# A change to a kernel

A Trainium2 kernel in raw Bass. Each change is traced through the code before it is run; then its result is given, and at the end why.

## The inputs

From the reference program:

~~~python
D_MODEL = 2048
BATCH = 1
SEQ = 256
DEPTH = 2
HEAD_DIM = 64
A_Q_HEADS = D_MODEL // (2 * HEAD_DIM)
A_KV_HEADS = 2
A_WINDOW = 128
B_HEADS = D_MODEL // (2 * HEAD_DIM)
C_HEADS = D_MODEL // HEAD_DIM
C_PAIRS = ((128, 1), (512, 4), (2048, 16))
BLOCK = 128
D_FF = ((8 * D_MODEL // 3 + 255) // 256) * 256
N_EVEN = (DEPTH + 1) // 2
N_ODD = DEPTH // 2
EVEN_IN = (A_Q_HEADS + 2 * A_KV_HEADS + 3 * B_HEADS) * HEAD_DIM
EVEN_OUT = (A_Q_HEADS + B_HEADS) * HEAD_DIM
ODD_IN = 3 * C_HEADS * HEAD_DIM
ODD_OUT = C_HEADS * HEAD_DIM
RMS_EPS = 1e-6
kernel_name = 'hybrid_swa_sink_stickbreak_dilated'
_drawn_inputs = setup_inputs
def setup_inputs(seed: int = 0) -> dict:
    key = jax.random.key(seed)
    ks = jax.random.split(key, 15)
    def normal(k, shape, scale):
        return jax.random.normal(k, shape, jnp.float32) * scale
    out_scale = (2.0 * DEPTH) ** -0.5
    return {
        'x': normal(ks[0], (BATCH, SEQ, D_MODEL), 1.0),
        'attn_norm': 1.0 + normal(ks[1], (DEPTH, D_MODEL), 0.1),
        'ffn_norm': 1.0 + normal(ks[2], (DEPTH, D_MODEL), 0.1),
        'even_w_in': normal(ks[3], (N_EVEN, D_MODEL, EVEN_IN), D_MODEL ** -0.5),
        'even_q_norm': 1.0 + normal(ks[4], (N_EVEN, HEAD_DIM), 0.1),
        'even_k_norm': 1.0 + normal(ks[5], (N_EVEN, HEAD_DIM), 0.1),
        'even_sinks': normal(ks[6], (N_EVEN, A_Q_HEADS), 0.5),
        'even_w_out': normal(ks[7], (N_EVEN, EVEN_OUT, D_MODEL), EVEN_OUT ** -0.5 * out_scale),
        'odd_w_in': normal(ks[8], (N_ODD, D_MODEL, ODD_IN), D_MODEL ** -0.5),
        'odd_q_norm': 1.0 + normal(ks[9], (N_ODD, HEAD_DIM), 0.1),
        'odd_k_norm': 1.0 + normal(ks[10], (N_ODD, HEAD_DIM), 0.1),
        'odd_w_out': normal(ks[11], (N_ODD, ODD_OUT, D_MODEL), ODD_OUT ** -0.5 * out_scale),
        'ffn_w_gate': normal(ks[12], (DEPTH, D_MODEL, D_FF), D_MODEL ** -0.5),
        'ffn_w_up': normal(ks[13], (DEPTH, D_MODEL, D_FF), D_MODEL ** -0.5),
        'ffn_w_down': normal(ks[14], (DEPTH, D_FF, D_MODEL), D_FF ** -0.5 * out_scale),
    }
def setup_inputs(seed=0):
    import zlib
    import numpy as np
    out = dict(_drawn_inputs(seed))
    spreads = {}
    factors = {'even_q_norm': 6.21,
     'even_k_norm': 5.646,
     'even_sinks': 23.683,
     'odd_q_norm': 4.162,
     'odd_k_norm': 4.096}
    for name, (base, spread) in spreads.items():
        noise = np.random.default_rng([zlib.crc32(name.encode()), seed]).standard_normal(out[name].shape)
        drawn = base * np.exp(spread * noise) if base else spread * noise
        out[name] = __import__('jax').numpy.asarray(drawn.astype(out[name].dtype))
    for name, factor in factors.items():
        out[name] = (out[name] * factor).astype(out[name].dtype)
    return out
~~~

## The kernel

This version passes the check below. Parts that the changes do not touch are left out, as marked.

~~~python
from contextlib import ExitStack, contextmanager
import numpy as np
import concourse.bass as bass
from concourse import mybir
F32 = mybir.dt.float32
F32R = mybir.dt.float32r
ALU = mybir.AluOpType
ACT = mybir.ActivationFunctionType
AX_X = mybir.AxisListType.X
P = 128
HD = 64
GROUP = 8
NB = 512
# ... lines 14 to 17 left out
AHEAD = 3
EPS = 1e-6
# ... lines 20 to 28 stand in the diff
    def past(self, n):
        return self.i is not None or self.c >= n
    def value(self, more=0, unit=1):
        at = (self.c + more) * unit
        return at if self.i is None else self.i * (self.per * unit) + at
    def slot(self, ring, more=0):
        assert self.per % ring == 0
        return (self.c + more) % ring
    def turn(self, ring, more=0, plus=0, unit=1):
        at = ((self.c + more) // ring + plus) * unit
        return at if self.i is None else self.i * (self.per // ring * unit) + at
class Counts:
    def __init__(self):
        self.half = Count()
        self.chunk = Count()
        self.x = Count()
        self.xT = Count()
# ... lines 46 to 60 stand in the diff
            for v, k in every:
                v.i, v.per = (i, k) if k else (None, 0)
            yield i
            for (v, k), c in zip(every, start):
# ... lines 65 to 82 stand in the diff
    dist = np.concatenate([q - k, q + P - k, q - k], 1)
    in_a = (dist >= 0) & (dist < 128)
# ... lines 85 to 96 left out
        "slopes": np.tile(np.concatenate([2.0 ** (-8.0 * np.arange(1, n_a + 1) / n_a),
                                          2.0 ** (-8.0 * np.arange(1, n_c + 1) / n_c)]), (P, 1)),
# ... lines 99 to 102 left out
def decoder_kernel(nc, widths, x_in, attn_norm, ffn_norm, even_w_in, even_q_norm, even_k_norm, even_sinks,
                   even_w_out, odd_w_in, odd_q_norm, odd_k_norm, odd_w_out, w_gate, w_up, w_down,
                   consts, c_mask_in, out):
    _, SEQ, D = x_in.shape
    FF = w_gate.shape[2]
    MT = SEQ // P
    KT = D // P
    JB = D // NB
    FB = FF // NB
    FK = FF // P
    NA = even_sinks.shape[1]
    NC = D // HD
    CG = NC // GROUP
    assert MT == 2 and KT == 16 and JB == 4 and NA == 2 * GROUP and FF % NB == 0
    AQ, AK = NA * HD, 2 * HD
    OFF, at = {}, 0
# ... lines 119 to 125 left out
    with ExitStack() as ctx:
        def sb(name, shape, dt, stack=ctx):
            return stack.enter_context(nc.sbuf_tensor(name, shape, dt))
        def sem(name):
            return ctx.enter_context(nc.semaphore(name))
# ... lines 131 to 137 left out
        with ExitStack() as s1:
            stage_hi = sb("stage_hi", [P, 4, SEQ], F32R, s1)
            stage_lo = sb("stage_lo", [P, 4, SEQ], F32R, s1)
            hT = sb("hT", [P, FK, SEQ], F32, s1)
            silu_g = sb("silu_g", [P, MT, NB], F32, s1)
            hid = sb("hid", [P, MT, NB], F32, s1)
        oT_hi = sb("oT_hi", [P, KT, SEQ], F32R)
        oT_lo = sb("oT_lo", [P, KT, SEQ], F32R)
        q_nat = sb("q_nat", [P, MT, NB], F32)
        k_nat = sb("k_nat", [P, MT, NB], F32)
        v_nat = sb("v_nat", [P, MT, NB], F32)
# ... lines 149 to 155 stand in the diff
        c = {n: sb(n, [P, w], F32) for n, w in widths.items()}
        ident = c["ident"]
        gains = sb("gains", [P, 2 * 2 * KT], F32)
        qk_gain = sb("qk_gain", [P, 4], F32)
        sinks = sb("sinks", [P, NA], F32)
# ... lines 161 to 165 left out
        smax = sb("smax", [P, 2, 2], F32)
        nmax = sb("nmax", [P, 2, 2], F32)
        den = sb("den", [P, 2, 2], F32)
# ... lines 169 to 175 stand in the diff
        big_loaded = sem("big_loaded")
        x_loaded = [sem(f"x_loaded{j}") for j in range(JB)]
# ... lines 178 to 194 left out
        normed = sem("normed")
        qkT_done = sem("qkT_done")
# ... lines 197 to 209 stand in the diff
        hT_ready = sem("hT_ready")
        shi_ready = sem("shi_ready")
        slo_ready = sem("slo_ready")
        abs_ready = sem("abs_ready")
        exp_ready = sem("exp_ready")
# ... lines 215 to 217 left out
        dist_added = sem("dist_added")
        max_made = sem("max_made")
        den_made = sem("den_made")
        rden_made = sem("rden_made")
        sp_made = sem("sp_made")
# ... lines 223 to 226 left out
        def xT_banks(j, pair):
            return (work[0:2], work[2:4], acc[0:2])[j % 2 if pair is None else pair]
# ... lines 229 to 234 stand in the diff
                    eng.wait_ge(free, taken.value())
        def walk(eng, e):
            n = Counts()
            e.n = n
            norm_a = e.norm_a
# ... lines 240 to 245 left out
            def xT(gain, j, needs=None, pair=None):
                e.xT(gain, j, needs, pair)
                n.xT.c += 1
            def norm_b(t):
                e.norm_b(t)
                n.norm.c += 1
# ... lines 252 to 265 stand in the diff
                    half(src=src, kts=(2 * k, 2 * k + 1), acc_set=acc_set, start=k == 0, stop=k == 7,
                         needs=(xT_ready, x0 + k // 2 + 1) if first else None, added=added)
                    if extra:
                        extra(k)
# ... lines 270 to 275 left out
            def rms(step):
                if 0 <= step < JB:
                    e.squares(step)
# ... lines 279 to 301 stand in the diff
                x0 = n.x.c
# ... lines 303 to 309 stand in the diff
            def feed_forward(layer):
                x0 = n.x.c
# ... lines 312 to 386 left out
            def layer0(t):
                if t == 0:
                    norm_a(q_nat)
                if t == 2:
                    norm_b(q_nat)
# ... lines 392 to 418 stand in the diff
            block(1, extra=lambda k: layer0(16 + k))
            evacuate(k_nat, 1)
            block(0, extra=lambda k: layer0(24 + k))
            block(1, extra=lambda k: layer0(32 + k))
            evacuate(q_nat, 1)
            block(0, extra=lambda k: layer0(40 + k))
# ... lines 425 to 431 stand in the diff
                if k == 0:
                    down_residual(3, 1)
# ... lines 434 to 441 left out
            evacuate(k_nat, 1)
            block(0, extra=lambda k: norm_a(k_nat) if k == 1 else norm_b(k_nat) if k == 3 else None)
# ... lines 444 to 455 stand in the diff
                        norm_b(q_nat)
# ... lines 457 to 470 stand in the diff
            out_projection(3, "soft", NA + (CG - 1) * GROUP)
            feed_forward(1)
        def nothing(*args, **named):
# ... lines 474 to 485 stand in the diff
        block = ctx.enter_context(nc.Block())
        @block.sync
        def _(sp):
            n = Counts()
            def chunk(src, tiles=None):
                if n.chunk.past(RAW):
                    sp.wait_ge(lo_ready, n.chunk.value(1 - RAW, unit=2))
# ... lines 493 to 502 left out
            def out_projection(w):
                for which in (range(3), [3]):
                    for j in range(JB):
                        columns(w, slice(j * NB, (j + 1) * NB), which)
# ... lines 507 to 519 left out
            for j in range(JB):
# ... lines 521 to 523 left out
                if j == 0:
                    sp.dma_start(ident[:, :], consts[:, OFF["ident"]:OFF["ident"] + P]).then_inc(gain_loaded, 16)
# ... lines 526 to 528 left out
            for name in BIG:
                sp.dma_start(c[name][:, :], consts[:, OFF[name]:OFF[name] + widths[name]]).then_inc(big_loaded, 16)
            columns(even_w_in[0], slice(0, NB), range(2, KT // 4))
            for first in [NB] + [BQ + t * AQ + g * NB for g in range(2) for t in range(3)]:
# ... lines 533 to 539 stand in the diff
                    columns(odd_w_in[0], bass.ds(g * NB + t * D, NB))
            out_projection(odd_w_out[0])
            feed_forward(1)
            for j in range(JB):
                for m in range(MT):
                    sp.wait_ge(result_ready, j * MT + m + 1)
                    sp.dma_start(out[0, m * P:(m + 1) * P, j * NB:(j + 1) * NB],
                                 x[:, m, j * NB:(j + 1) * NB]).then_inc(stored, 16)
# ... lines 548 to 563 left out
                pool.tensor_tensor(rstd[:, :], msq[:, :], c["half"][:, 0:MT], ALU.pow).then_inc(rstd_ready, 1)
# ... lines 565 to 567 left out
                pool.tensor_tensor(hrstd[:, 0:w], hsum[:, 0:w], c["half"][:, 0:w], ALU.pow).then_inc(hrstd_ready, 1)
# ... lines 569 to 571 left out
        def _(act):
# ... lines 573 to 582 left out
            def begin():
# ... lines 584 to 587 left out
                act.activation(gains[:, :], work[3][:, 0:4 * KT], ACT.Copy).then_inc(gains_ready, 1)
                act.wait_ge(gains_ready, 1)
            def evacuate(dst, acc_set):
                n = e.n
# ... lines 592 to 598 stand in the diff
                    last = act.activation(dst[:, m, :], acc[2 * acc_set + m][:, :], ACT.Copy, scale=rstd[:, m:m + 1])
                last.then_inc(acc_free[acc_set], 1)
            def evacuate_kv(acc_set):
# ... lines 602 to 633 left out
            def qkT(src, dst, gain):
                act.wait_ge(qkT_done, e.n.qkT.value(1))
                if e.n.qkT.c == 0 and e.n.qkT.i is None:
                    act.wait_ge(qgain_made, 1)
                banks = work[2:4] if dst is kT else work[0:2]
                if src is k_dup:
                    banks = banks[0:1]
                scale = {PLAIN_Q: HD ** -0.5, PLAIN_K: 1.0}[gain] if gain < 0 else qk_gain[:, gain:gain + 1]
                for b, bank in enumerate(banks):
# ... lines 643 to 683 stand in the diff
                act.wait_ge(rstd_ready, n.rms.value())
                if n.sets[1].past(1):
                    act.wait_ge(acc_free[1], n.sets[1].value())
                for m in range(MT):
                    last = act.activation(silu_g[:, m, :], acc[2 * acc_set + m][:, :], ACT.Silu,
                                          scale=rstd[:, m:m + 1])
                last.then_inc(acc_free[acc_set], 1)
            def hidden(j):
# ... lines 692 to 696 left out
            def stage(kt, t):
                n = e.n
                act.wait_ge(hT_ready, n.hT.value())
                if n.kt.past(4):
                    act.wait_ge(half_used, n.half.value(-4))
# ... lines 702 to 708 stand in the diff
        def _(dve):
            def split(more):
# ... lines 711 to 741 left out
            def norm_a(t):
# ... lines 743 to 747 left out
                dve.tensor_tensor(sqv, v, v, ALU.mult).then_inc(sq_made, 1)
                dve.wait_ge(sq_made, k)
                dve.tensor_reduce(hsum[:, 0:w], sqv, AX_X, ALU.add).then_inc(hsum_made, 1)
                dve.wait_ge(hsum_made, k)
                dve.tensor_scalar(hsum[:, 0:w], hsum[:, 0:w], 1.0 / HD, EPS, ALU.mult, ALU.add).then_inc(hsum_ready, 1)
            def norm_b(t):
                v = heads_view(t)
                w = v.shape[1]
# ... lines 756 to 816 stand in the diff
                dve.wait_ge(sumsq_ready, n.rms.value(unit=JB))
                for m in range(MT):
# ... lines 819 to 848 left out
            def up(acc_set):
# ... lines 850 to 852 left out
                if n.hT.past(1):
                    dve.wait_ge(hT_done, n.hT.value())
# ... lines 855 to 859 left out
            def stage(kt, t):
                dve.wait_ge(shi_ready, e.n.kt.value(1))
# ... lines 862 to 868 stand in the diff
        def _(pe):
            def begin():
                pe.wait_ge(gain_loaded, 16 * 3)
                pe.transpose(work[3][:, 0:4 * KT], s_buf[0:4 * KT, 0, 0:P],
                             ident[0:4 * KT, 0:4 * KT]).then_inc(gainT_done, 1)
# ... lines 874 to 911 left out
            def four_by_two(src, banks, tiles=4):
                for t in range(tiles):
                    for m in range(MT):
                        at = (t % 2) * SEQ + m * P
                        last = pe.transpose(banks[t // 2][:, at:at + P], src(m, t), ident[:, :])
                return last
            def xT(gain, j, needs, pair):
# ... lines 919 to 927 left out
                four_by_two(lambda m, t: x[:, m, (4 * j + t) * P:(4 * j + t + 1) * P],
                            xT_banks(j, pair)).then_inc(xT_done, 1)
            def qkT(src, dst, gain):
                n = e.n
                if gain < 0:
# ... lines 933 to 1005 stand in the diff
def kernel(**inputs):
# ... lines 1007 to 1013 left out
    for name, a in [(name, inputs[name]) for name in _INS] + [('consts', consts), ('c_mask', c_mask)]:
        a = _np.ascontiguousarray(a)
        arrays[f"in_{name}_dram"] = a
        args.append(nc.dram_tensor(f"in_{name}_dram", a.shape, _mybir.dt.from_np(a.dtype), kind="ExternalInput").ap())
    args.append(nc.dram_tensor("out_0_dram", inputs['x'].shape, _mybir.dt.float32, kind="ExternalOutput").ap())
# ... lines 1019 to 1021 left out
~~~

## The check

Each version is built for the chip and then run in the instruction-level simulator with its race detector on. The run must end, and the outputs must be finite and agree with the reference within bounds. A version can fail by a data race, a semaphore race, a deadlock, NaN or inf, wrong values, a read of memory that it has not written, or a refusal by the build. The simulator fills memory that was never written with NaN and refuses most reads of bytes that still belong to an earlier tile.

## Change 1, to the kernel above

~~~diff
--- before.py
+++ after.py
@@ -20,9 +20,11 @@
 NEG = -1e30
 PLAIN_Q, PLAIN_K = -1, -2
 S384 = 3 * P
-SLOTS24 = ([1, 3, 5, 7, 10, 12, 15, 17], 2, 4)
-SLOTS18 = ([0, 2, 4, 6, 8, 10, 12, 13], 2, 4)
-SLOTS16 = ([0, 2, 4, 5, 7, 9, 11, 12], 2, 3)
+PAIRS = GROUP // 2
+FOUR = (0, 1, 2, 3)
+GROUPS_A = ((4, 7, 10, 13, 16, 19, 22, 25, 28, 31, 34), (0, 1, 2, 3, None, 4, 5, 6, 7))
+FIRST_B = ((38, 41, 44, 47, 50, 53), FOUR)
+SLOTS24 = ((1, 5, 9, 13, 17, 21), FOUR)
 class Count:
     def __init__(self):
         self.c, self.per, self.i = 0, 0, None
@@ -46,15 +48,14 @@
         self.rms = Count()
         self.norm = Count()
         self.qkT = Count()
-        self.head = Count()
-        self.oT = Count()
+        self.pair = Count()
         self.hT = Count()
         self.kt = Count()
         self.sets = [Count(), Count()]
     @contextmanager
     def loop(self, eng, rounds, sets=(0, 0), **per):
-        known = {"half": self.half, "chunk": self.chunk, "norm": self.norm, "qkT": self.qkT, "head": self.head,
-                 "oT": self.oT, "hT": self.hT, "kt": self.kt}
+        known = {"half": self.half, "chunk": self.chunk, "norm": self.norm, "qkT": self.qkT, "pair": self.pair,
+                 "hT": self.hT, "kt": self.kt}
         every = [(v, per.get(k, 0)) for k, v in known.items()] + list(zip(self.sets, sets))
         start = [v.c for v, _ in every]
         with eng.Fori(0, rounds) as i:
@@ -65,18 +66,16 @@
                 assert v.c == c + k, (v.c, c, k)
                 v.i, v.c, v.per = None, c + rounds * k, 0
 def steps_at(slots, k):
-    qk, mid, last = slots
+    at, pairs = slots
     out = []
-    for h in range(GROUP):
-        if qk[h] + last == k:
-            out.append(("pv", h))
-    for h in range(GROUP):
-        if qk[h] + mid == k:
-            out.append(("mid", h))
-    for h in range(GROUP):
-        if qk[h] == k:
-            out.append(("qk", h))
-    return out
+    for i, t in enumerate(at):
+        qk, mid, pv = (pairs[v] if 0 <= v < len(pairs) else None for v in (i, i - 1, i - 2))
+        gone = sum(v is not None for v in pairs[:max(i - 2, 0)])
+        if t == k:
+            out += [("mid", mid, gone), ("pv", pv, gone), ("qk", qk, gone)]
+        if t + 1 == k:
+            out += [("scale", qk, gone), ("evac", pv, gone)]
+    return [step for step in out if step[1] is not None]
 def make_constants(n_a, n_c):
     q = np.arange(P)[:, None]
     k = np.arange(P)[None, :]
@@ -149,7 +148,6 @@
         qT = sb("qT", [P, 4, SEQ], F32)
         kT = sb("kT", [P, 4, SEQ], F32)
         sq = sb("sq", [P, MT, NB], F32)
-        o_nat = sb("o_nat", [P, MT, NB], F32)
         s_buf = sb("s_buf", [P, 2, S384], F32)
         p_buf = sb("p_buf", [P, 2, S384], F32)
         t_buf = sb("t_buf", [P, 2, S384], F32)
@@ -169,7 +167,8 @@
         sink_e = sb("sink_e", [P, 2, 2], F32)
         rden = sb("rden", [P, 2, 2], F32)
         acc = [ctx.enter_context(nc.psum_tensor(f"acc{i}", [P, NB], F32)) for i in range(4)]
-        work = [ctx.enter_context(nc.psum_tensor(f"work{i}", [P, NB], F32)) for i in range(4)]
+        work_all = ctx.enter_context(nc.psum_tensor("work", [P, 4, NB], F32))
+        work = [work_all[:, i, :] for i in range(4)]
         down_bank = [work[0:2], acc[0:2], work[2:4], acc[2:4]]
         raw_loaded = [sem(f"raw_loaded{i}") for i in range(RAW)]
         const_loaded = sem("const_loaded")
@@ -197,13 +196,12 @@
         qkT_ready = sem("qkT_ready")
         s_done = sem("s_done")
         s_ready = sem("s_ready")
+        p_made = sem("p_made")
         mid_done = sem("mid_done")
         pt_ready = sem("pt_ready")
         log_ready = sem("log_ready")
         mid_ready = sem("mid_ready")
         o_done = sem("o_done")
-        o_ready = sem("o_ready")
-        oT_done = sem("oT_done")
         ohi_ready = sem("ohi_ready")
         oT_ready = sem("oT_ready")
         hT_done = sem("hT_done")
@@ -229,6 +227,14 @@
         def heads_view(t):
             return t.rearrange("p m (h d) -> p (m h) d", d=HD)
         k_dup = k_nat[:, 0, :].rearrange("p (m n) -> p m n", m=MT)
+        def score_banks(j, kind):
+            b0 = 0 if kind == "soft" else 2 * (j % 2)
+            return work_all[:, b0:b0 + 2, 0:S384]
+        def out_banks(j, kind):
+            b0 = 2 if kind == "soft" else 2 * (j % 2)
+            return work_all[:, b0:b0 + 2, S384:NB]
+        def both(t):
+            return t.unsqueeze(1).broadcast_to([P, 2, S384])
         def taken_out(eng, n):
             for free, taken in zip(acc_free, n.sets):
                 if taken.past(1):
@@ -252,14 +258,11 @@
             def qkT(src, dst, gain):
                 e.qkT(src, dst, gain)
                 n.qkT.c += 1
-            def oT(kt0, later=0):
-                e.oT(kt0, later)
-                n.oT.c += 1
-            def attend(slots, k, kind, layer_c=None, kv=None):
-                for what, h in steps_at(slots, k):
-                    e.attend(what, h, kind, layer_c, kv)
-                if k == slots[0][-1] + slots[2]:
-                    n.head.c += GROUP
+            def attend(slots, k, kind, kt0, layer_c=None, kv=None):
+                for what, j, gone in steps_at(slots, k):
+                    e.attend(what, j, gone, kind, kt0, layer_c, kv)
+                if k == slots[0][-1] + 1:
+                    n.pair.c += sum(v is not None for v in slots[1])
             def block(acc_set, src=(xT_hi, xT_lo), extra=None, first=False, added=None):
                 x0 = n.xT.c // JB * JB if n.xT.c % JB else n.xT.c - JB
                 for k in range(8):
@@ -279,23 +282,19 @@
                 if step == JB:
                     e.rms()
                     n.rms.c += 1
-            def out_projection(gain, kind, layer_c, first_oT=None):
+            def out_projection(gain, kind, layer_c):
                 src = (oT_hi, oT_lo)
-                o0 = n.oT.c // CG * CG
+                p0 = n.pair.c // (KT) * KT
                 last = KT // 2 - 2
                 k = 0
                 for j in range(JB):
                     for cc in range(last):
                         half(src=src, kts=(2 * cc, 2 * cc + 1), acc_set=j % 2, start=cc == 0, stop=cc == last - 1,
-                             needs=(oT_ready, o0 + cc // 2 + 1))
-                        if k == 0 and first_oT is not None:
+                             needs=(oT_ready, p0 + 2 * cc + 2))
+                        if k == 0 and kind == "stick":
                             qkT(q_nat, qT, PLAIN_Q)
                             qkT(k_nat, kT, PLAIN_K)
-                        attend(SLOTS24, k, kind, layer_c)
-                        if k == 1 and first_oT is not None:
-                            oT(first_oT)
-                        if k == 22:
-                            oT(3 * 4)
+                        attend(SLOTS24, k, kind, 3 * 4, layer_c)
                         k += 1
                     e.partial(acc[2 * (j % 2):2 * (j % 2) + 2], j)
                     n.sets[j % 2].c += 1
@@ -303,7 +302,7 @@
                 for j in range(JB):
                     for cc in (last, last + 1):
                         half(src=src, kts=(2 * cc, 2 * cc + 1), acc_set=j % 2, start=cc == last,
-                             stop=cc == last + 1, needs=(oT_ready, o0 + 4), added=x0 + j - 1 if j >= 2 else None)
+                             stop=cc == last + 1, needs=(oT_ready, p0 + 2 * cc + 2), added=x0 + j - 1 if j >= 2 else None)
                     residual(acc[2 * (j % 2):2 * (j % 2) + 2])
                     if j >= 1:
                         xT(gain, j - 1, x0 + j)
@@ -392,27 +391,21 @@
                 if t == 3:
                     qkT(k_dup, kT, 1)
                     qkT(q_nat, qT, 0)
-                if 4 <= t < 20:
-                    attend(SLOTS16, t - 4, "soft", 0, 0)
+                attend(GROUPS_A, t, "soft", 0, 0, 0)
                 if t == 9:
                     norm_a(q_nat)
                 if t == 11:
                     norm_b(q_nat)
-                if t == 20:
+                if t == 16:
                     qkT(q_nat, qT, 0)
+                if t == 17:
                     evacuate(q_nat, 0)
-                    oT(0, later=2)
-                if 21 <= t < 37:
-                    attend(SLOTS16, t - 21, "soft", GROUP, 1)
                 if t == 36:
                     evacuate(v_nat, 0)
                 if t == 37:
                     qkT(q_nat, qT, PLAIN_Q)
                     qkT(k_nat, kT, PLAIN_K)
-                if t >= 38:
-                    attend(SLOTS18, t - 38, "stick")
-                if t == 38:
-                    oT(4)
+                attend(FIRST_B, t, "stick", 8)
             block(1, extra=layer0)
             evacuate(q_nat, 1)
             block(0, extra=lambda k: layer0(8 + k))
@@ -425,7 +418,7 @@
             evacuate(k_nat, 0)
             block(1, extra=lambda k: layer0(48 + k))
             evacuate(v_nat, 1)
-            out_projection(2, "stick", None, first_oT=8)
+            out_projection(2, "stick", None)
             feed_forward(0)
             x0 = n.x.c
             def with_queries(k):
@@ -444,12 +437,12 @@
             evacuate(v_nat, 0)
             qkT(q_nat, qT, 2)
             qkT(k_nat, kT, 3)
-            with n.loop(eng, CG - 1, half=24, norm=2, qkT=2, head=GROUP, oT=1, sets=(2, 1)) as g:
+            with n.loop(eng, CG - 1, half=24, norm=2, qkT=2, pair=PAIRS, sets=(2, 1)) as g:
                 slope0 = g * GROUP + NA
-                block(0, extra=lambda k: attend(SLOTS24, k, "soft", slope0))
+                block(0, extra=lambda k: attend(SLOTS24, k, "soft", g * 4, slope0))
                 evacuate(q_nat, 0)
                 def c2(k):
-                    attend(SLOTS24, k + 8, "soft", slope0)
+                    attend(SLOTS24, k + 8, "soft", g * 4, slope0)
                     if k == 1:
                         norm_a(q_nat)
                     if k == 3:
@@ -457,14 +450,13 @@
                 block(1, extra=c2)
                 evacuate(k_nat, 1)
                 def c3(k):
-                    attend(SLOTS24, k + 16, "soft", slope0)
+                    attend(SLOTS24, k + 16, "soft", g * 4, slope0)
                     if k == 1:
                         norm_a(k_nat)
                     if k == 3:
                         norm_b(k_nat)
-                    if k == 6:
+                    if k == 5:
                         qkT(q_nat, qT, 2)
-                        oT(g * 4, later=1)
                 block(0, extra=c3)
                 evacuate(v_nat, 0)
                 qkT(k_nat, kT, 3)
@@ -474,12 +466,12 @@
             return None
         class Steps:
             def __init__(self, begin=nothing, first_split=nothing, half=nothing, evacuate=nothing,
-                         evacuate_kv=nothing, xT=nothing, norm_a=nothing, norm_b=nothing, qkT=nothing, oT=nothing,
+                         evacuate_kv=nothing, xT=nothing, norm_a=nothing, norm_b=nothing, qkT=nothing,
                          attend=nothing, partial=nothing, residual=nothing, down_residual=nothing,
                          squares=nothing, rms=nothing, gate=nothing, up=nothing, hidden=nothing, stage=nothing):
                 self.n, self.begin, self.first_split = None, begin, first_split
                 self.half, self.evacuate, self.evacuate_kv, self.xT = half, evacuate, evacuate_kv, xT
-                self.norm_a, self.norm_b, self.qkT, self.oT, self.attend = norm_a, norm_b, qkT, oT, attend
+                self.norm_a, self.norm_b, self.qkT, self.attend = norm_a, norm_b, qkT, attend
                 self.partial, self.residual, self.down_residual = partial, residual, down_residual
                 self.squares, self.rms = squares, rms
                 self.gate, self.up, self.hidden, self.stage = gate, up, hidden, stage
@@ -533,7 +525,7 @@
                 columns(even_w_in[0], slice(first, first + NB))
             out_projection(even_w_out[0])
             feed_forward(0)
-            sp.wait_ge(s_ready, 2 * GROUP)
+            sp.wait_ge(s_ready, 2 * PAIRS)
             sp.dma_start(c["a_mask"][:, :], c_mask_in).then_inc(mask_loaded, 16)
             with n.loop(sp, CG, chunk=12) as g:
                 for t in range(3):
@@ -592,7 +584,7 @@
                 act.wait_ge(half_used, n.half.value())
                 act.wait_ge(rstd_ready, n.rms.value())
                 if dst is v_nat:
-                    act.wait_ge(o_done, n.head.value())
+                    act.wait_ge(o_done, n.pair.value())
                 elif n.qkT.past(1):
                     act.wait_ge(qkT_done, n.qkT.value())
                 for m in range(MT):
@@ -643,41 +635,44 @@
                     last = act.activation(dst[:, 2 * b:2 * b + 2, :].rearrange("p a b -> p (a b)"), bank[:, :],
                                           ACT.Copy, scale=scale)
                 last.then_inc(qkT_ready, 1)
-            def oT(kt0, later):
-                act.wait_ge(oT_done, e.n.oT.value(1))
-                for b in range(2):
-                    last = act.activation(oT_hi[:, bass.ds(kt0 + 2 * b, 2), :].rearrange("p a b -> p (a b)"),
-                                          work[2 + b][:, :], ACT.Copy)
-                last.then_inc(ohi_ready, 1)
-            def attend(what, h, kind, slope, kv):
-                n, b = e.n, h % 2
-                head = n.head.value(h + 1)
+            def attend(what, j, gone, kind, kt0, slope, kv):
+                n = e.n
+                pair = n.pair.value(j + 1)
+                before = n.pair.value(j) if n.pair.past(1) or j else None
+                if what == "evac":
+                    act.wait_ge(o_done, pair)
+                    dst = oT_hi[:, bass.ds(kt0 + j, 1), :].rearrange("p a (m q) -> p (a m) q", m=MT)
+                    act.activation(dst, out_banks(j, kind), ACT.Copy).then_inc(ohi_ready, 1)
+                if (what, kind) == ("mid", "soft"):
+                    act.wait_ge(mid_done, pair)
+                    if before is not None:
+                        act.wait_ge(o_done, before)
+                    act.activation(t_buf[:, :, :], work_all[:, 2:4, 0:S384], ACT.Copy).then_inc(pt_ready, 1)
+                if (what, kind) == ("mid", "stick"):
+                    act.wait_ge(s_ready, pair)
+                    act.wait_ge(o_done, before)
+                    act.activation(p_buf[:, :, :], s_buf[:, :, :], ACT.Exp).then_inc(pt_ready, 1)
                 if (what, kind) == ("qk", "soft"):
-                    act.wait_ge(s_ready, head)
-                    for m, (lo, hi) in enumerate(((0, P), (P, S384))):
-                        last = act.activation(p_buf[:, b, lo:hi], s_buf[:, b, lo:hi], ACT.Exp,
-                                              bias=nmax[:, b, m:m + 1], accum_out=den[:, b, m:m + 1])
-                    if kv is not None:
-                        last = act.activation(sink_e[:, b, :], nmax[:, b, :], ACT.Exp,
-                                              bias=sinks[:, slope + h:slope + h + 1])
-                    last.then_inc(mid_ready, 1)
-                if (what, kind) == ("mid", "soft"):
-                    act.wait_ge(mid_done, head)
-                    if n.head.past(2) or h >= 2:
-                        act.wait_ge(o_done, n.head.value(h - 1))
-                    act.activation(t_buf[:, b, :], work[2 + b][:, 0:S384], ACT.Copy).then_inc(pt_ready, 1)
+                    act.wait_ge(s_ready, pair)
+                    if before is not None:
+                        act.wait_ge(mid_done, before)
+                    for b in range(2):
+                        for m, (lo, hi) in enumerate(((0, P), (P, S384))):
+                            last = act.activation(p_buf[:, b, lo:hi], s_buf[:, b, lo:hi], ACT.Exp,
+                                                  bias=nmax[:, b, m:m + 1], accum_out=den[:, b, m:m + 1])
+                        if kv is not None:
+                            at = slope + 2 * j + b
+                            last = act.activation(sink_e[:, b, :], nmax[:, b, :], ACT.Exp, bias=sinks[:, at:at + 1])
+                    last.then_inc(p_made, 1)
                 if (what, kind) == ("qk", "stick"):
-                    act.wait_ge(s_done, head)
-                    k = head - NA
-                    act.activation(s_buf[:, b, :], work[h % 4][:, 0:S384], ACT.Abs).then_inc(abs_ready, 1)
+                    act.wait_ge(s_done, pair)
+                    act.wait_ge(pt_ready, before)
+                    k = pair - NA // 2
+                    act.activation(s_buf[:, :, :], score_banks(j, kind), ACT.Abs).then_inc(abs_ready, 1)
                     act.wait_ge(abs_ready, k)
-                    act.activation(s_buf[:, b, :], s_buf[:, b, :], ACT.Exp, scale=-1.0).then_inc(exp_ready, 1)
+                    act.activation(s_buf[:, :, :], s_buf[:, :, :], ACT.Exp, scale=-1.0).then_inc(exp_ready, 1)
                     act.wait_ge(exp_ready, k)
-                    act.activation(s_buf[:, b, :], s_buf[:, b, :], ACT.Ln, bias=1.0).then_inc(log_ready, 1)
-                if (what, kind) == ("mid", "stick"):
-                    act.wait_ge(s_ready, head)
-                    act.wait_ge(o_done, n.head.value(h - 1))
-                    act.activation(p_buf[:, b, :], s_buf[:, b, :], ACT.Exp).then_inc(pt_ready, 1)
+                    act.activation(s_buf[:, :, :], s_buf[:, :, :], ACT.Ln, bias=1.0).then_inc(log_ready, 1)
             def gate(acc_set):
                 n = e.n
                 act.wait_ge(half_used, n.half.value())
@@ -702,7 +697,7 @@
                 act.activation(stage_hi[:, t, :], hT[:, bass.ds(kt, 1), :].rearrange("p a b -> p (a b)"),
                                ACT.Copy).then_inc(shi_ready, 1)
             e = Steps(begin=begin, first_split=split, half=lambda **w: split(AHEAD), evacuate=evacuate,
-                      evacuate_kv=evacuate_kv, xT=xT_high, squares=squares, qkT=qkT, oT=oT, attend=attend,
+                      evacuate_kv=evacuate_kv, xT=xT_high, squares=squares, qkT=qkT, attend=attend,
                       gate=gate, hidden=hidden, stage=stage)
             walk(act, e)
         @block.vector
@@ -756,61 +751,70 @@
                 dve.wait_ge(hrstd_ready, e.n.norm.value(1))
                 dve.tensor_tensor(v, v, hrstd[:, 0:w].unsqueeze(2).broadcast_to([P, w, HD]),
                                   ALU.mult).then_inc(normed, 1)
-            def oT(kt0, later):
-                dve.wait_ge(ohi_ready, e.n.oT.value(1))
-                for b in range(2):
-                    at = bass.ds(kt0 + 2 * b, 2)
-                    last = dve.tensor_tensor(oT_lo[:, at, :].rearrange("p a b -> p (a b)"), work[2 + b][:, :],
-                                             oT_hi[:, at, :].rearrange("p a b -> p (a b)").bitcast(F32), ALU.subtract)
-                last.then_inc(oT_ready, 1)
-            def attend(what, h, kind, slope, kv):
-                n, b = e.n, h % 2
-                head = n.head.value(h + 1)
+            def attend(what, j, gone, kind, kt0, slope, kv):
+                n = e.n
+                pair = n.pair.value(j + 1)
+                soft = pair if kv is not None else pair - NA // 2
+                if what == "evac":
+                    dve.wait_ge(ohi_ready, pair)
+                    at = bass.ds(kt0 + j, 1)
+                    halves = "p a (m q) -> p (a m) q"
+                    dve.tensor_tensor(oT_lo[:, at, :].rearrange(halves, m=MT), out_banks(j, kind),
+                                      oT_hi[:, at, :].rearrange(halves, m=MT).bitcast(F32),
+                                      ALU.subtract).then_inc(oT_ready, 1)
+                if (what, kind) == ("mid", "stick"):
+                    dve.wait_ge(mid_done, pair)
+                    dve.tensor_tensor(s_buf[:, :, :], score_banks(j, kind), both(c["b_mask"][:, :]),
+                                      ALU.add).then_inc(s_ready, 1)
                 if (what, kind) == ("qk", "soft"):
-                    at = bass.ds(slope + h, 1)
-                    if kv == 0 and h == 0:
+                    if kv == 0 and j == 0:
                         dve.wait_ge(big_loaded, 16 * len(BIG))
-                    dve.wait_ge(s_done, head)
-                    dve.scalar_tensor_tensor(out=s_buf[:, b, :], in0=c["minus_dist"][:, :], scalar=c["slopes"][:, at],
-                                             in1=work[b][:, 0:S384], op0=ALU.mult, op1=ALU.add).then_inc(dist_added, 1)
-                    soft = head if kv is not None else head - NA
+                    dve.wait_ge(s_done, pair)
+                    for b in range(2):
+                        at = bass.ds(slope + 2 * j + b, 1)
+                        last = dve.scalar_tensor_tensor(out=s_buf[:, b, :], in0=c["minus_dist"][:, :],
+                                                        scalar=c["slopes"][:, at], in1=work[b][:, 0:S384],
+                                                        op0=ALU.mult, op1=ALU.add)
+                    last.then_inc(dist_added, 1)
                     if kv is None:
                         dve.wait_ge(mask_loaded, 16)
                     dve.wait_ge(dist_added, soft)
                     dve.nop(nofuse=True)
-                    for m, (lo, hi) in enumerate(((0, P), (P, S384))):
-                        last = dve.tensor_tensor_reduce(s_buf[:, b, lo:hi], s_buf[:, b, lo:hi], c["a_mask"][:, lo:hi],
-                                                        1.0, -3e38, ALU.add, ALU.max, smax[:, b, m:m + 1])
+                    for b in range(2):
+                        for m, (lo, hi) in enumerate(((0, P), (P, S384))):
+                            last = dve.tensor_tensor_reduce(s_buf[:, b, lo:hi], s_buf[:, b, lo:hi],
+                                                            c["a_mask"][:, lo:hi], 1.0, -3e38, ALU.add, ALU.max,
+                                                            smax[:, b, m:m + 1])
                     last.then_inc(max_made, 1)
                     dve.wait_ge(max_made, soft)
-                    floor = -3e38 if kv is None else sinks[:, slope + h:slope + h + 1]
-                    dve.tensor_scalar(nmax[:, b, :], smax[:, b, :], floor, -1.0, ALU.max, ALU.mult).then_inc(s_ready, 1)
+                    if kv is None:
+                        last = dve.tensor_scalar(nmax[:, :, :], smax[:, :, :], -1.0, None, ALU.mult)
+                    else:
+                        for b in range(2):
+                            at = slope + 2 * j + b
+                            last = dve.tensor_scalar(nmax[:, b, :], smax[:, b, :], sinks[:, at:at + 1], -1.0,
+                                                     ALU.max, ALU.mult)
+                    last.then_inc(s_ready, 1)
+                if (what, kind) == ("scale", "soft"):
+                    dve.wait_ge(p_made, soft)
+                    if kv is not None:
+                        dve.tensor_tensor(den[:, :, :], den[:, :, :], sink_e[:, :, :], ALU.add).then_inc(den_made, 1)
+                        dve.wait_ge(den_made, pair)
+                    dve.reciprocal(rden[:, :, :], den[:, :, :]).then_inc(rden_made, 1)
+                    dve.wait_ge(rden_made, soft)
+                    for b in range(2):
+                        for m, (lo, hi) in enumerate(((0, P), (P, S384))):
+                            last = dve.tensor_scalar(p_buf[:, b, lo:hi], p_buf[:, b, lo:hi], rden[:, b, m:m + 1],
+                                                     None, ALU.mult)
+                    last.then_inc(mid_ready, 1)
                 if (what, kind) == ("qk", "stick"):
-                    dve.wait_ge(log_ready, head - NA)
-                    dve.scalar_tensor_tensor(out=t_buf[:, b, :], in0=work[h % 4][:, 0:S384], scalar=0.0,
-                                             in1=s_buf[:, b, :], op0=ALU.max, op1=ALU.add).then_inc(sp_made, 1)
-                    dve.wait_ge(sp_made, head - NA)
-                    dve.tensor_tensor(t_buf[:, b, :], t_buf[:, b, :], c["b_keep"][:, :],
+                    stick = pair - NA // 2
+                    dve.wait_ge(log_ready, stick)
+                    dve.scalar_tensor_tensor(out=t_buf[:, :, :], in0=score_banks(j, kind), scalar=0.0,
+                                             in1=s_buf[:, :, :], op0=ALU.max, op1=ALU.add).then_inc(sp_made, 1)
+                    dve.wait_ge(sp_made, stick)
+                    dve.tensor_tensor(t_buf[:, :, :], t_buf[:, :, :], both(c["b_keep"][:, :]),
                                       ALU.mult).then_inc(mid_ready, 1)
-                if (what, kind) == ("mid", "stick"):
-                    dve.wait_ge(mid_done, head)
-                    dve.tensor_tensor(s_buf[:, b, :], work[h % 4][:, 0:S384], c["b_mask"][:, :],
-                                      ALU.add).then_inc(s_ready, 1)
-                if what == "pv":
-                    dve.wait_ge(o_done, head)
-                    o = o_nat[:, :, h * HD:(h + 1) * HD]
-                    bank = work[2 + b] if kind == "soft" else work[h % 4]
-                    src = bank[:, S384:NB].rearrange("p (m d) -> p m d", m=MT)
-                if (what, kind) == ("pv", "soft"):
-                    if kv is not None:
-                        dve.tensor_tensor(den[:, b, :], den[:, b, :], sink_e[:, b, :], ALU.add).then_inc(den_made, 1)
-                        dve.wait_ge(den_made, head)
-                    dve.reciprocal(rden[:, b, :], den[:, b, :]).then_inc(rden_made, 1)
-                    dve.wait_ge(rden_made, head if kv is not None else head - NA)
-                    dve.tensor_tensor(o, src, rden[:, b, :].unsqueeze(2).broadcast_to([P, MT, HD]),
-                                      ALU.mult).then_inc(o_ready, 1)
-                if (what, kind) == ("pv", "stick"):
-                    dve.tensor_copy(o, src).then_inc(o_ready, 1)
             def partial(banks, j):
                 n = e.n
                 dve.wait_ge(half_used, n.half.value())
@@ -862,7 +866,7 @@
                 dve.tensor_tensor(stage_lo[:, t, :], hT[:, bass.ds(kt, 1), :].rearrange("p a b -> p (a b)"),
                                   stage_hi[:, t, :].bitcast(F32), ALU.subtract).then_inc(slo_ready, 1)
             e = Steps(first_split=first_split, half=lambda **w: split(AHEAD - 1), evacuate_kv=evacuate_kv, xT=xT_low,
-                      rms=rms, norm_a=norm_a, norm_b=norm_b, oT=oT, attend=attend, partial=partial,
+                      rms=rms, norm_a=norm_a, norm_b=norm_b, attend=attend, partial=partial,
                       residual=residual, down_residual=down_residual, up=up, stage=stage)
             walk(dve, e)
         @block.tensor
@@ -933,73 +937,73 @@
                     taken_out(pe, n)
                 else:
                     pe.wait_ge(normed, n.norm.value())
-                if n.head.past(1):
-                    pe.wait_ge(o_ready, n.head.value())
-                if dst is kT and n.oT.past(1):
-                    pe.wait_ge(oT_ready, n.oT.value())
+                if dst is kT and n.pair.past(1):
+                    pe.wait_ge(oT_ready, n.pair.value())
                 banks = work[2:4] if dst is kT else work[0:2]
                 four_by_two(lambda m, t: src[:, m, t * P:(t + 1) * P], banks,
                             2 if src is k_dup else 4).then_inc(qkT_done, 1)
-            def oT(kt0, later):
-                n = e.n
-                pe.wait_ge(o_ready, n.head.value())
-                pe.wait_ge(qkT_ready, n.qkT.value(-later))
-                four_by_two(lambda m, t: o_nat[:, m, t * P:(t + 1) * P], work[2:4]).then_inc(oT_done, 1)
             def hidden(j):
                 n = e.n
                 pe.wait_ge(acc_free[1], n.sets[1].value())
                 if n.hT.past(1):
                     pe.wait_ge(hT_ready, n.hT.value())
                 four_by_two(lambda m, t: hid[:, m, t * P:(t + 1) * P], work[2:4]).then_inc(hT_done, 1)
-            def attend(what, h, kind, slope, kv):
-                n, b = e.n, h % 2
-                head = n.head.value(h + 1)
-                rows = slice(b * HD, (b + 1) * HD)
-                bank = work[h % 4]
-                if what == "qk" and h == 0:
+            def attend(what, j, gone, kind, kt0, slope, kv):
+                n = e.n
+                pair = n.pair.value(j + 1)
+                rows = [slice(b * HD, (b + 1) * HD) for b in range(2)]
+                if what == "pv":
+                    pe.wait_ge(pt_ready, pair)
+                    if n.pair.past(1) or j:
+                        pe.wait_ge(oT_ready, n.pair.value(j))
+                    pt, o = t_buf if kind == "soft" else p_buf, out_banks(j, kind)
+                    for k, m, first, stop in ((0, 1, True, False), (0, 0, True, True), (1, 1, False, True)):
+                        for b in range(2):
+                            h = 2 * (j % 4) + b if kv is None else j // 4
+                            last = pe.matmul(o[rows[b], m, :], v_nat[:, k, h * HD:(h + 1) * HD],
+                                             pt[:, b, (k + m) * P:(k + m + 1) * P], start=first, stop=stop)
+                    last.then_inc(o_done, 1)
+                if (what, kind) == ("mid", "soft"):
+                    pe.wait_ge(mid_ready, pair)
+                    if n.pair.past(1) or j:
+                        pe.wait_ge(pt_ready, n.pair.value(j))
+                    if n.pair.past(1) or gone:
+                        pe.wait_ge(oT_ready, n.pair.value(gone))
+                    for b in range(2):
+                        for k in range(3):
+                            last = pe.transpose(work[2 + b][:, k * P:(k + 1) * P], p_buf[:, b, k * P:(k + 1) * P],
+                                                ident[:, :])
+                    last.then_inc(mid_done, 1)
+                if (what, kind) == ("mid", "stick"):
+                    pe.wait_ge(mid_ready, pair)
+                    pe.wait_ge(oT_ready, n.pair.value(gone))
+                    banks = score_banks(j, kind)
+                    for b in range(2):
+                        pe.matmul(banks[:, b, :], c["tri"][:, :], t_buf[:, b, :], start=False, stop=False,
+                                  skip_group_check=True)
+                        last = pe.matmul(banks[:, b, P:SEQ], c["ones"][:, :], t_buf[:, b, SEQ:S384], start=False,
+                                         stop=True, skip_group_check=True)
+                    last.then_inc(mid_done, 1)
+                if what == "qk" and j == 0:
                     pe.wait_ge(qkT_ready, n.qkT.value())
                     taken_out(pe, n)
                 if (what, kind) == ("qk", "soft"):
-                    key = h // 2 if kv is None else kv
-                    pe.matmul(work[b][:, 0:P], qT[rows, h // 2, 0:P], kT[rows, key, 0:P], start=True, stop=True)
-                    pe.matmul(work[b][:, P:S384], qT[rows, h // 2, P:SEQ], kT[rows, key, :],
-                              start=True, stop=True).then_inc(s_done, 1)
-                if (what, kind) == ("mid", "soft"):
-                    pe.wait_ge(mid_ready, head)
-                    if h >= 2:
-                        pe.wait_ge(o_ready, n.head.value(h - 1))
-                    elif n.oT.past(1):
-                        pe.wait_ge(oT_ready, n.oT.value())
-                    for k in range(3):
-                        last = pe.transpose(work[2 + b][:, k * P:(k + 1) * P], p_buf[:, b, k * P:(k + 1) * P],
-                                            ident[:, :])
-                    last.then_inc(mid_done, 1)
+                    key = j if kv is None else j // 4
+                    for m, (lo, hi) in ((1, (P, S384)), (0, (0, P))):
+                        for b in range(2):
+                            last = pe.matmul(work[b][:, lo:hi], qT[rows[b], j % 4, m * P:(m + 1) * P],
+                                             kT[rows[b], key, 0:hi - lo], start=True, stop=True)
+                    last.then_inc(s_done, 1)
                 if (what, kind) == ("qk", "stick"):
-                    if h >= 4:
-                        pe.wait_ge(o_ready, n.head.value(h - 3))
-                    elif h >= 2:
-                        pe.wait_ge(oT_ready, n.oT.value())
-                    pe.matmul(bank[:, 0:SEQ], kT[rows, h // 2, 0:P], qT[rows, h // 2, :], start=True, stop=False,
-                              skip_group_check=True)
-                    pe.matmul(bank[:, SEQ:S384], kT[rows, h // 2, P:SEQ], qT[rows, h // 2, P:SEQ], start=False,
-                              stop=False, skip_group_check=True).then_inc(s_done, 1)
-                if (what, kind) == ("mid", "stick"):
-                    pe.wait_ge(mid_ready, head)
-                    pe.matmul(bank[:, 0:SEQ], c["tri"][:, :], t_buf[:, b, 0:SEQ], start=False, stop=False,
-                              skip_group_check=True)
-                    pe.matmul(bank[:, P:SEQ], c["ones"][:, :], t_buf[:, b, SEQ:S384], start=False, stop=False,
-                              skip_group_check=True)
-                    pe.matmul(bank[:, SEQ:S384], c["tri"][:, :], t_buf[:, b, SEQ:S384], start=False, stop=True,
-                              skip_group_check=True).then_inc(mid_done, 1)
-                if what == "pv":
-                    pe.wait_ge(pt_ready, head)
-                    pt, o = (t_buf, work[2 + b]) if kind == "soft" else (p_buf, bank)
-                    vs = slice(h * HD, (h + 1) * HD) if kv is None else slice(kv * HD, (kv + 1) * HD)
-                    pe.matmul(o[:, S384:S384 + HD], pt[:, b, 0:P], v_nat[:, 0, vs], start=True, stop=True)
-                    pe.matmul(o[:, S384 + HD:NB], pt[:, b, P:SEQ], v_nat[:, 0, vs], start=True, stop=False)
-                    pe.matmul(o[:, S384 + HD:NB], pt[:, b, SEQ:S384], v_nat[:, 1, vs], start=False,
-                              stop=True).then_inc(o_done, 1)
-            e = Steps(begin=begin, half=half, xT=xT, qkT=qkT, oT=oT, hidden=hidden, attend=attend)
+                    banks = score_banks(j, kind)
+                    for b in range(2):
+                        pe.matmul(banks[:, b, 0:SEQ], kT[rows[b], j, 0:P], qT[rows[b], j, :], start=True, stop=False,
+                                  skip_group_check=True)
+                    for b in range(2):
+                        last = pe.matmul(banks[:, b, SEQ:S384], kT[rows[b], j, P:SEQ], qT[rows[b], j, P:SEQ],
+                                         start=False, stop=False, skip_group_check=True)
+                    last.then_inc(s_done, 1)
+            e = Steps(begin=begin, half=half, xT=xT, qkT=qkT, hidden=hidden, attend=attend)
             walk(pe, e)
 _INS = ['x', 'attn_norm', 'ffn_norm', 'even_w_in', 'even_q_norm', 'even_k_norm', 'even_sinks', 'even_w_out',
         'odd_w_in', 'odd_q_norm', 'odd_k_norm', 'odd_w_out', 'ffn_w_gate', 'ffn_w_up', 'ffn_w_down']
~~~

### Trace

1. The diff in order.
   - Slots: `SLOTS18`/`SLOTS16` go. `GROUPS_A`, `FIRST_B` and a new `SLOTS24` schedule head pairs.
   - Counters: `head` and `oT` become `pair`.
   - Memory: `o_nat` (4 KiB a partition) goes. `work` becomes one four-bank tensor with views.
   - Semaphores: `p_made` added; `o_ready` and `oT_done` removed.
   - `score_banks`/`out_banks`: columns 0:384 and 384:512. Soft uses banks 0:2 and 2:4; stick puts both in `2*(j%2)`.
   - Walk, waits on `pair`, and SP's `s_ready` threshold 8.
   - ACT, DVE and PE `attend` rewritten; PV now writes transposed output, evacuated directly into `oT`.

2. Schedule. Slot i runs `mid` i-1, `pv` i-2, `qk` i; `scale` i and `evac` i-2 follow one step later. `GROUPS_A` has 11 slots for 9 entries: slot 10 (t=34) does pv 7, t=35 evacuates, `pair`=8. `FIRST_B` ends with evac 3 at t=54, within 55; `pair`=12. `SLOTS24` ends at 22, within 23; `pair`=16. The layer-1 loop adds 4 on each of 3 trips, then the last group brings 32. `p0` is 0, then 16, and `p0 + 2 * cc + 2` covers tiles 2cc and 2cc+1 (14 and 16 for the last two).

3. Shapes and values. `o[rows[b], m, :]` is 64 by 128, with head b on its 64 partitions, so two heads form one 128-row `oT` tile. Probability block k+m gives 0, 1 and 2 as before. A-group keys and values use `j//4`, queries `j%4`, slopes and sinks `2*j+b`, up to 15. Probabilities are scaled before transposing by `rden[:, b, m]`, which is legal per query row. Stick keeps its key-major layout. The combined `tri` matmul over 384 columns equals the former two.

4. Accumulation bits. Does pv's `start=True` harm scores? In slot i, pv i-2 precedes qk i in the same stick banks; qk restarts them, and mid i is the next write there, since pv i-1 uses the other pair of banks. Inside pv, the two heads occupy different quadrants and m=0 lies in another bank, so the bits for m=1 survive until its second matmul. The rule that the clear covers bank × written quadrants agrees.

5. Soft buffers. ACT's t_buf copy waits `mid_done` and `o_done, before`, so pv i-2 has finished both reading t_buf and writing banks 2:4. PE's next transposes wait `pt_ready` for that copy and `oT_ready` for `gone`. At slot 6, pair 4 has gone=4, all of group 0; at slot 4, pair 3 has gone=2, and pair 2 evacuates later. pv j waits `oT_ready` j. p_buf is rewritten only after `mid_done, before`. s_buf and nmax are rewritten by DVE after scale j-1 waited `p_made`; den is rewritten after `s_ready`, which follows that scale on DVE. Score banks 0:2 are rewritten after PE waited `mid_ready`.

6. The second A query group: only `j == 0` waits `qkT_ready`. Can pair 4 read old `qT`? At t=16 ACT runs `qkT`, then at t=17 evac 2. At t=19 PE first does pv 3, which waits `oT_ready` 3; that needs `ohi_ready` 3, issued by ACT after its qT write. The Trainium skill's PSUM page states that ScalarE's queue is strict FIFO, so this chain carries the new qT and frees banks 0:2. The other direction is held by `qkT_done`, behind old qk on PE.

7. The removed `o_ready` wait in `qkT`. For qT at t=37, banks 0:2 were last read by pair 7's DVE add, which its mid waited for. Before the stick projection, pair 2 of `FIRST_B` used banks 0:2, and pv 3 waited its `oT_ready`. For kT, the full `oT_ready` wait stands. In the loop, qT at local k=5 follows mid 3 as well.

8. Stick banks: qk i has no wait for evac i-2 in the same banks. Take qk 2 and evac 0. ACT issues evac 0 only after its qk 2, whose `act.wait_ge(s_done, pair)` needs PE's qk 2 finished. The output columns are untouched by those matmuls. PE's next write there, mid 2 in slot 3, waits `oT_ready` with gone=1. PE therefore never writes during either evacuation.

9. Two reads remain: DVE's `in0=score_banks(j, kind)` for pair 2 may run while ACT's evac 0 reads `out_banks` in the same two banks. ACT has emitted `log_ready`, and its evac 0 waits only for `o_done`, already reached. No printed wait separates them. Columns differ and neither writes, so no value depends on their order; on silicon the Trainium skill's PSUM page counts read against read as a collision. It is the weakest place. Whether the check reports two reads is not shown by any printed line.

10. Stick WAR. t_buf is rewritten after DVE waited `mid_done` for j-1, and at pair 8 after evac 7 (`ohi_ready` follows `o_done`). p_buf waits `o_done, before`. s_buf's Abs waits `pt_ready, before`, which also follows DVE's addition. Counts `pair - NA // 2` run 1..8 for stick; soft runs 1..8, then from 9 at pair 17.

11. Removing `o_nat` shifts addresses. The `s1` area is 4+4+44+4+4 = 60 KiB; the later tensors through `sq` are 32+12+8+4 = 56 KiB. If the allocator reuses that area in order, `s_buf` and part of `p_buf` now overlap `hid`. Is that ordered? DVE's `up` writes hid after PE's FFN halves (its exact wait is unprinted), behind PE's pv and the ACT reads PE waited for. Layer 1 writes s_buf after `s_done`, behind PE's hid transposes. Both directions follow PE order.

12. Other edges. `s_ready` 8 means all A pairs have read the mask. v_nat is replaced after `o_done` for all counted pairs (8, 12, 16, then each loop total). `work_all` is 4 banks beside acc's 4, eight in all. Every DVE instruction has at most one PSUM tensor, and no GpSimd operand enters PSUM. Same-engine chains retain waits: `dist_added`, `max_made`, `den_made`, `rden_made`, `sp_made`, `abs_ready`.

13. Weighing: no write race, wrong index or cycle appears. The riskiest access is qk i over banks holding unevacuated output, closed by ACT's `act.wait_ge(s_done, pair)` before evac and PE's `oT_ready` wait with `gone`. The unordered pair of reads in step 9 leaves some chance of a bank-conflict report. The forecast is a pass.

Verdict before the run: it passes the check (chance of passing: 70 in 100).

### Result

The version failed with a data race.

~~~text
PsumBankConflict: PSUM bank conflict (core 0): DVE READ(work) and the earlier Activation READ(work) both use PSUM bank 4, partitions 0-31, and nothing orders them: the earlier instruction is Activation instruction #195 and engine DVE is only synchronized with Activation instructions through #193.
Prior Instruction I-1041 : ACT Activation wait:S[o_done]>=9 out=[dt.float32r@oT_hi_set+2048:[[4096, 128], [1, 256]]] in=[dt.float32@work_set+384:[[2048, 128], [512, 2], [1, 128]], 0, 1, 0] func=ActivationFunctionType.Copy  update:S[ohi_ready]++1
Current Instruction I-3034 : DVE TensorScalarPtr wait:S[log_ready]>=3 out=[dt.float32@t_buf_set:[[768, 128], [1, 768]]] in=[dt.float32@work_set:[[2048, 128], [512, 2], [1, 384]], 0, dt.float32@s_buf_set:[[768, 128], [1, 768]]] op0=AluOpType.max reverse0=False op1=AluOpType.add reverse1=False apply_transpose=False is_tensor_scalar_addr=False is_scalar_tensor_tensor=True is_tensor_tensor_scan=False negate_second_output=False  update:S[sp_made]++1
~~~

## Trying a fix

Step 9 found it: `ohi_ready` with `o_done` >=9 is ACT's `evac` 0, and `log_ready` >=3 is DVE's `qk` 2, both on bank 4. DVE must wait for ACT's `evac` of pair j-2; waiting there leaves both engines' order unchanged and also covers j=3.

~~~diff
--- before.py
+++ after.py
@@ -811,4 +811,6 @@
                     stick = pair - NA // 2
                     dve.wait_ge(log_ready, stick)
+                    if j >= 2:
+                        dve.wait_ge(ohi_ready, n.pair.value(j - 1))
                     dve.scalar_tensor_tensor(out=t_buf[:, :, :], in0=score_banks(j, kind), scalar=0.0,
                                              in1=s_buf[:, :, :], op0=ALU.max, op1=ALU.add).then_inc(sp_made, 1)
~~~

For j=2 the wait is `ohi_ready` >=9, the very read in the message; for j=3 it is 10. ACT's evac needs only `o_done` of pair j-2, which PE issues before `qk` j, so no attend step closes a cycle. The risk is ACT's `split(AHEAD)` standing between `qk` and `evac`: its ring waits are partly unprinted, but DVE's lo split already runs ahead. Soft banks show no similar pair of reads. A later hidden fault remains possible. Chance of passing: 84 in 100.

The patched version passed the check.

The run bears out that the missing order between DVE's max/add and ACT's `evac` of pair j-2 was the fault, and shows that the added wait brings neither a deadlock nor a second report; the patched version was not run on a chip. It cures the fault. For j=2 and j=3 it gives up the overlap of that DVE read with the evac. That DVE's lo split "already runs ahead" rests partly on left-out lines.

## Why change 1 failed

The deciding rule is on the Trainium skill's PSUM page and in the message: two engines on one bank and quadrant conflict, reads included, even at disjoint columns. The page measured ScalarE-read with VectorE-read raising `PSUM_COLLISION`, mostly with wrong data, so on a chip the results can be wrong when the reads overlap.

Before change 1, DVE's own `dve.tensor_copy(o, src)` took the stick output from the bank. In the stick `attend`, ACT's only read of a head's bank was the Abs, which stood before its own `log_ready`, so it could not meet that head's max/add on DVE.

The trace in hindsight. Step 9 found the exact pair and discounted it: "Columns differ and neither writes, so no value depends on their order." The page it cites says that colliding readers mostly get wrong data, so that clause is false on the chip. It then left open "Whether the check reports two reads", although the check runs with a race detector on and fails a version by a data race. With no ordering wait found, the page's rule should have decided the forecast.

Step 13 named the PE write as riskiest, although step 8 had closed it. Steps 8 and 10 covered PE writes and SBUF reuse; they do not order ACT's evac against DVE's max/add.

To carry over. When a change moves a PSUM evacuation to another engine or puts scores and outputs in one bank, list every TensorE, ACT and DVE access per bank and quadrant, reads included and columns ignored, and for each pair on different engines find the waits, direct or through other engines, that order it one way or the other.
